# A change to a kernel

A Trainium2 kernel in Tile. Each change is traced through the code before it is run; then its result is given, and at the end why.

## The inputs

From the reference program:

~~~python
D_MODEL = 1024
BATCH = 1
SEQ = 512
DEPTH = 2
GRID_W = 64
CTX_LEN = 256
N_EVEN = (DEPTH + 1) // 2
N_ODD = DEPTH // 2
N_MOD = 6
POOL_WINDOWS = (2, 4, 8, 16)
POOL_GROUPS = len(POOL_WINDOWS)
D_POOL = D_MODEL // 2
POOL_GW = D_POOL // POOL_GROUPS
D_CONV = D_MODEL // 2
CONV_W = 31
AB_IN = D_POOL + 2 * D_CONV
AB_MIX = D_POOL + D_CONV
MLSTM_HEADS = 4
MLSTM_DH = D_MODEL // 8
D_MLSTM = MLSTM_HEADS * MLSTM_DH
MLSTM_CHUNK = 128
N_GATE = 4 * MLSTM_HEADS
ATT_QH = 8
ATT_KVH = 2
ATT_DH = D_MODEL // 16
ATT_GROUP = ATT_QH // ATT_KVH
ATT_BLOCK = 128
ROPE_THETA = 10000.0
ROPE_F = ATT_DH // 4
CD_SPLITS = (D_MLSTM, D_MLSTM, D_MLSTM, D_MLSTM, N_GATE, ATT_QH * ATT_DH, ATT_KVH * ATT_DH, ATT_KVH * ATT_DH)
CD_IN = sum(CD_SPLITS)
CD_CUTS = tuple(sum(CD_SPLITS[:i + 1]) for i in range(len(CD_SPLITS) - 1))
CD_MIX = D_MLSTM + ATT_QH * ATT_DH
PEER_HEADS = 8
PEER_NKEYS = 128
PEER_N = PEER_NKEYS * PEER_NKEYS
PEER_TOPK = 16
PEER_DKEY = 256
PEER_BLOCK = 128
~~~

The reference program's inputs, by name, type and shape:

~~~text
x: float32 [1, 512, 1024]
c: float32 [1, 1024]
ctx: float32 [1, 256, 1024]
c_ctx: float32 [1024]
mod_w: float32 [2, 1024, 6144]
mod_b: float32 [2, 6144]
ln_g: float32 [2, 2, 1024]
ln_b: float32 [2, 2, 1024]
ab_w_in: float32 [1, 1024, 1536]
pool_w: float32 [1, 4, 128, 128]
pool_ls: float32 [1, 512]
conv_w: float32 [1, 31, 512]
conv_b: float32 [1, 512]
conv_ln_g: float32 [1, 512]
conv_ln_b: float32 [1, 512]
ab_w_out: float32 [1, 1024, 1024]
cd_w_in: float32 [1, 1024, 2832]
mlstm_gate_b: float32 [1, 4, 4]
mlstm_norm_g: float32 [1, 512]
q_norm_g: float32 [1, 64]
k_norm_g: float32 [1, 64]
cd_w_out: float32 [1, 1024, 1024]
peer_w_q: float32 [2, 1024, 2048]
peer_keys: float32 [2, 2, 128, 128]
peer_u: float32 [2, 16384, 1024]
peer_v: float32 [2, 16384, 1024]
~~~

## The kernel

This version passes the check below. Parts that the changes do not touch are left out, as marked.

~~~python
import math
from contextlib import ExitStack, contextmanager, nullcontext
import numpy as np
import concourse.bass as bass
import concourse.tile as tile
from concourse import mybir
F32 = mybir.dt.float32
F32R = mybir.dt.float32r
BF16 = mybir.dt.bfloat16
I32 = mybir.dt.int32
U32 = mybir.dt.uint32
AF = mybir.ActivationFunctionType
OP = mybir.AluOpType
AX = mybir.AxisListType
P = 128
D = 1024
KB = D // P
NLAT, NCTX = 4, 2
NTOK = (NLAT + NCTX) * P
# ... lines 20 to 22 left out
HEADS = 8
TOPK = 16
NCHUNK = 128
GRP = 4
GG = 8
V_ORDER = (("w_lo", "w", "v_raw", "w_hi", "v_hi", "v_lo"), ("w", "v_hi", "v_raw", "w_hi", "w_lo", "v_lo"))
TG = 16
# ... lines 30 to 36 left out
RB = (4, 5)
AQ = 0
LG = (1, 0)
LAGS = (3, 4, 5, 6)
PA = (6, 12)
TM = (5, 5)
QL = (2, 2)
LM = (2, 4, 6, 8, 10, 12)
MQ = 1
XB = 3
MO = 1
# ... lines 48 to 53 stand in the diff
CONV_W = 31
ROPE_F = 16
class Tracked:
    def __init__(self, engine):
        self.engine, self.last = engine, None
    def matmul(self, *args, **kw):
        self.last = self.engine.matmul(*args, **kw)
        return self.last
    def transpose(self, *args, **kw):
        self.last = self.engine.transpose(*args, **kw)
        return self.last
def kernel_body(tc, a, out):
    nc = tc.nc
    V, S, G, PE, SP = nc.vector, nc.scalar, nc.gpsimd, Tracked(nc.tensor), nc.sync
# ... lines 68 to 76 stand in the diff
    def bcast(ap, n):
        return bass.AP(tensor=ap.tensor, offset=ap.offset, ap=[[0, P], [1, n]])
    kp = pool(ctx, "consts")
    dr = pool(ctx, "scratch", 1, DRAM)
    NL = NLAT * P
    def kt(shape, name, dt=F32):
        return kp.tile(shape, dt, name=name)
    small = kt([P, a["smalls"].shape[1]], "small")
    SP.dma_start(small, a["smalls"])
    off = [0]
    def part(*shape):
        n = int(np.prod(shape))
# ... lines 89 to 97 left out
    iota, row = kt([P, P], "iota"), kt([P, 1], "row")
    G.iota(iota, pattern=[[1, P]], base=0, channel_multiplier=0, allow_small_or_imprecise_dtypes=True)
    G.iota(row, pattern=[[1, 1]], base=0, channel_multiplier=1, allow_small_or_imprecise_dtypes=True)
    ident = kt([P, P], "ident")
    V.tensor_scalar(ident, iota, row, None, op0=OP.is_equal)
    iota16 = kt([P, TOPK], "iota16", BF16)
# ... lines 104 to 106 left out
    class Operand:
        class Cols:
            def __init__(self, parts):
                self.parts = parts
            def __getitem__(self, at):
                p, k, sl = at
                for c0, part in reversed(self.parts):
                    if sl.start >= c0:
                        return part[p, k, sl.start - c0:sl.stop - c0]
        def __init__(self, n, name, cut=None):
            self.stack = ExitStack()
            self.pool = p = pool(self.stack, name, side="right")
            self.bounds = [(0, n)] if cut is None else [(0, cut), (cut, n)]
            self.hi, self.lo = ([(c0, p.tile([P, KB, c1 - c0], F32R, name=f"{name}{z}{c0}")) for c0, c1 in self.bounds]
                                for z in "hl")
            self.hi, self.lo = (v[0][1] if cut is None else self.Cols(v) for v in (self.hi, self.lo))
            self.name = name
        def fill(self, b, src):
            for c0, c1 in self.bounds:
                split(self.hi[:, b, c0:c1], self.lo[:, b, c0:c1], src[:, c0:c1])
        def freed(self):
# ... lines 128 to 133 stand in the diff
    anchor, loaded, copied = [None], [None], [None]
    scT = kt([P, KB, 2], "scT")
    S.activation(scT, cT, AF.Silu)
    modT = [kt([P, 48, 2], f"modT{l}") for l in range(2)]
    mrow = [kt([P, P], f"mrow{i}") for i in range(2)]
    mcount = [0]
    for r in mrow:
        G.memset(r, 0.0)
    def mod_piece(l, j, w, pp, tag="small", bufs=2, after=None, queue=SP):
        nb = KB // len(w)
        ps = pp.tile([P, P], F32, name="modp", tag=tag, bufs=bufs)
        for k in range(KB):
            if k % nb == 0:
# ... lines 147 to 152 left out
        row = mrow[mcount[0] % 2]
        pt = pp.tile([P, P], F32, name="modt", tag=tag, bufs=bufs)
# ... lines 155 to 158 left out
        pt = pt.rearrange("p (g r) -> p g r", r=32)[:, :, :2]
# ... lines 160 to 163 left out
    def gate_rows(dst, l, blk, s, wp, pp, tag="small", bufs=2):
        for h in range(2):
            ps = pp.tile([P, 512], F32, name="gps", tag=tag, bufs=bufs)
            for b in range(4):
                dg = wp.tile([P, P], F32, name="gdiag", bufs=2)
                V.tensor_scalar(dg, ident, modT[l][:, blk + 4 * h + b, s:s + 1], None, op0=OP.mult)
                PE.matmul(ps[:, b * P:(b + 1) * P], ones, dg, start=True, stop=True)
            S.copy(dst[:, h * 512:(h + 1) * 512], ps)
    def rstd_of(r, var, eps, wp, shape, tag, bufs=2):
# ... lines 173 to 177 left out
        V.tensor_tensor(q, r, r, op=OP.mult)
        V.tensor_tensor(q, q, s, op=OP.mult)
        V.tensor_scalar(q, q, -0.5, 1.5, op0=OP.mult, op1=OP.add)
        V.tensor_tensor(r, r, q, op=OP.mult)
    def like(v, shape_of):
        return v if len(shape_of.shape) == len(v.shape) else v.rearrange("p (b n) -> p b n", n=P)
    def resid_norm(y, xsrc, gb, wp, bufs=2, tp=None, tmp=None, xb=2, cut=1):
        tp = tp or wp
        xt = tp.tile([P, D], F32, name="rl_x", bufs=xb)
        SP.dma_start(xt, xsrc)
        tmp = wp.tile([P, D], F32, name="rl_tmp", tag="rl_tmp", bufs=bufs) if tmp is None else tmp
# ... lines 189 to 202 left out
    def resid_ln(y, xsrc, dst, gb, lg, lb, wp, xo=None, bufs=2, tp=None, xb=2, cut=1):
        xt, tmp, mean, r = resid_norm(y, xsrc, gb, wp, bufs, tp, None, xb, cut)
        halves = [slice(h * D // cut, (h + 1) * D // cut) for h in range(cut)]
        for sl in halves:
            V.scalar_tensor_tensor(tmp[:, sl], tmp[:, sl], mean, lg[:, sl], op0=OP.subtract, op1=OP.mult)
        xo = xt if xo is None else xo
        for h, sl in enumerate(halves):
            V.scalar_tensor_tensor(xo[:, sl], tmp[:, sl], r, lb[:, sl], op0=OP.mult, op1=OP.add)
            (S if h else SP).dma_start(dst[:, sl], xo[:, sl])
    def normed(y, xsrc, gb, wp, bufs=2, tp=None, tmp=None, xb=2, cut=1):
        xt, tmp, mean, r = resid_norm(y, xsrc, gb, wp, bufs, tp, tmp, xb, cut)
        nb = wp.tile([P, 1], F32, name="rl_nb", bufs=2)
# ... lines 215 to 225 left out
    def affine(xn, dst, lg, lb, queue=SP):
        V.tensor_tensor(xn, xn, lg, op=OP.mult)
        V.tensor_tensor(xn, xn, lb, op=OP.add)
# ... lines 229 to 237 left out
    def split(hi, lo, src):
        copied[0] = S.copy(hi, src)
        return V.tensor_tensor(lo, src, hi.bitcast(F32), op=OP.subtract)
# ... lines 241 to 247 left out
    def chunk_parts(wp, bufs=2, tag="c"):
        return [wp.tile([P, KB, P], F32R, name=f"c_{z}", tag=f"{tag}_{z}", bufs=bufs) for z in ("hi", "lo")]
    def load_chunk(src, wp, bufs=2, tag="c", rbufs=3, parts=()):
        raw = wp.tile([P, KB, P], F32, name="c_raw", tag=tag + "_raw", bufs=rbufs)
        loaded[0] = SP.dma_start(raw, src)
        wh, wl = parts.pop() if parts else chunk_parts(wp, bufs, tag)
        anchor[0] = split(wh, wl, raw)
        return wh, wl
    def turn(hf, ps, xt, t, scale, shift, all_act=False, b0=0):
        s = 0 if t < NLAT else 1
        n = ps.shape[1]
        for i in range(n):
            b = b0 + i
            PE.transpose(ps[:, i], xt[:, b] if len(xt.shape) == 3 else xt[:, b * P:(b + 1) * P], ident)
        for i in range(n):
            b = b0 + i
            m, c = scale[:, b, s:s + 1], shift[:, b, s:s + 1]
            if i < n // 2 and not all_act:
                V.tensor_scalar(hf[:, b], ps[:, i], m, c, op0=OP.mult, op1=OP.add)
            else:
                S.activation(hf[:, b], ps[:, i], AF.Identity, bias=c, scale=m)
# ... lines 269 to 286 stand in the diff
        for s, g in enumerate(gb):
            gate_rows(g, l, 16, s, wp, pp, *small)
        lg = wp.tile([P, D], F32, name="lg")
        lb = wp.tile([P, D], F32, name="lb")
# ... lines 291 to 299 stand in the diff
            if hf is not None:
                parts_of(op, t, hf)
            affine(xn, x_d[2 * l][t], lg, lb, G)
        for t in ORDER[l]:
            yield t
# ... lines 305 to 320 stand in the diff
                    finish(*held)
            held = t, xn, None, None
        t, xn = held[:2]
# ... lines 324 to 335 stand in the diff
        wl = wp.tile([P, KB, D], F32R, name="wol")
        for k in range(KB):
            raw = rp.tile([P, D], F32, name="wo_raw", tag=tag, bufs=2)
            SP.dma_start(raw, src[k * P:(k + 1) * P])
            split(wh[:, k], wl[:, k], raw)
# ... lines 341 to 347 stand in the diff
    def mixer0(gt):
        with ExitStack() as es:
            xp = pool(es, "m0x")
            ec = ExitStack()
            cp = pool(ec, "m0c")
            e3 = ExitStack()
            ppS = pool(e3, "m0psS", 1, PSUM)
            ppB = pool(e3, "m0psB", 1, PSUM)
            e4 = ExitStack()
            wp = pool(e4, "m0w")
            ea = ExitStack()
            mw = pool(ea, "m0mod", side="right")
# ... lines 360 to 367 left out
            for k in range(KB):
                xt = wp.tile([P, NTOK], F32, name="xt", bufs=4)
# ... lines 370 to 376 left out
            def zchunk(m):
                wh, wl = load_chunk(a["ab_w_in"][m], wp, 2, "c", 2)
# ... lines 379 to 516 left out
            for g in range(4):
                sq = wp.tile([P, NTOK], F32, name="csq", bufs=2)
                for c0, o, ln in segs:
                    V.tensor_tensor(cacc[:, g, c0:c0 + ln], cacc[:, g, c0:c0 + ln], rs[:, o:o + ln], op=OP.mult)
                    S.activation(sq[:, o:o + ln], cacc[:, g, c0:c0 + ln], AF.Silu, bias=conv_lb[:, g:g + 1],
                                 scale=conv_g[:, g:g + 1])
                op.fill(4 + g, sq)
            e5.close()
            e3.close()
            xsrc = a["x_tok"].rearrange("(t p) d -> t p d", p=P)
            wp = pool(es, "po")
            pp = pool(es, "po_ps", 1, PSUM)
            def wops():
# ... lines 530 to 536 stand in the diff
    def cd_weights(wp, w0, n):
        raw = wp.tile([P, KB, 272], F32, name="t_raw", bufs=2)
        SP.dma_start(raw[:, :, :n], a["cd_w_tok"].rearrange("(b p) n -> p b n", p=P)[:, :, w0:w0 + n])
        wh = wp.tile([P, KB, 272], F32R, name="t_hi", bufs=2)
        wl = wp.tile([P, KB, 272], F32R, name="t_lo", bufs=2)
        split(wh[:, :, :n], wl[:, :, :n], raw[:, :, :n])
        return wh, wl
    def peer(op, l, gt, xdst):
        dense, gath = DENSE[l], GATH[l]
        nd, ng = len(dense), len(gath)
        n = nd * P
        ntg = n // TG
        KEPT = NCHUNK - KEEP[l]
        A_d = dr.tile([NCHUNK // GRP, P, GRP, n], F32, name=f"A_d{l}")
        G_d = dr.tile([P, ntg, P, TG], F32, name=f"G_d{l}")
        ps_, evg = ExitStack(), ExitStack()
        gp = pool(ps_, "gth")
        gate = [gp.tile([P, P], F32, name=f"g_gate{i}") for i in range(ng)]
        idx = [gp.tile([P, P], I32, name=f"g_idx{i}") for i in range(ng)]
        act = gp.tile([P, P], F32, name="g_act")
        pgt = [gp.tile([P, D], F32, name=f"pg{s}") for s in range(2 if l == 0 else 1)]
        def gather(i):
            acc, h = gt["acc"][:, i], gt["h"][:, i]
            for tab in range(2):
                for s in range(P):
                    row = gp.tile([P, D], F32, name="g_row", bufs=6)
                    G.indirect_dma_start(out=row, out_offset=None, in_=a[f"peer_{'uv'[tab]}{l}"],
                                         in_offset=bass.IndirectOffsetOnAxis(ap=idx[i][:, s:s + 1], axis=0))
                    w = act[:, s:s + 1]
                    if tab == 0:
                        V.scalar_tensor_tensor(row, row, 1.0, h, op0=OP.mult, op1=OP.mult, accum_out=w)
                    elif s == 0:
                        V.tensor_scalar(acc, row, w, None, op0=OP.mult)
                    else:
                        V.scalar_tensor_tensor(acc, row, w, acc, op0=OP.mult, op1=OP.add)
                    yield
                if tab == 0:
                    S.activation(act, act, AF.Gelu)
                    V.tensor_tensor(act, act, gate[i], op=OP.mult)
        def gathers():
            for i in range(ng):
                yield from gather(i)
        gq = gathers()
        state = {"g": 0}
# ... lines 581 to 590 left out
            qts = [cw.tile([P, 512], F32, name="qT", tag="at", bufs=2)]
            keys = wp.tile([P, 2, P], F32, name="keys")
            SP.dma_start(keys, a["keysT"][l])
            sv = wp.tile([P, nd + ng, 16, TOPK], F32, name="sv")
            sib = wp.tile([P, nd + ng, 16, TOPK], BF16, name="sib")
            def scores(m, ps, tiles):
                nt = len(tiles)
                qT = qts.pop() if qts else cw.tile([P, 512], F32, name="qT", tag="at", bufs=2)
                S.copy(qT[:, :nt * P], ps)
                ps2 = pp.tile([P, 4, P], F32, name="scps", tag="misc", bufs=4)
                si = wp.tile([P, 4, TOPK], U32, name="si", bufs=2)
                for i in range(nt):
                    PE.matmul(ps2[:, i], qT[:, i * P:(i + 1) * P], keys[:, m % 2], start=True, stop=True)
                for i, t in enumerate(tiles):
                    src = ps2[:, i]
                    s2 = wp.tile([P, P], F32, name="s2", bufs=2)
                    V.max(sv[:, t, m, 0:8], src)
                    V.max_index(si[:, i, 0:8], sv[:, t, m, 0:8], src)
                    V.match_replace(s2, sv[:, t, m, 0:8], src, NEG)
                    V.max(sv[:, t, m, 8:16], s2)
                    V.max_index(si[:, i, 8:16], sv[:, t, m, 8:16], s2)
                V.tensor_copy(sib[:, tiles[0]:tiles[0] + nt, m], si[:, :nt])
# ... lines 613 to 674 left out
                pt = pp.tile([P, 3, P], F32, name="ijps", tag="misc", bufs=4)
                for i in range(3):
                    PE.transpose(pt[:, i], fl[:, i], ident)
                tr = wp.tile([P, 3, P], F32, name="ijT", bufs=2)
# ... lines 679 to 685 left out
                    stg = wp.tile([P, P, TG], F32, name="stage", bufs=2)
                    for b in range(TG // W8):
                        n0 = g * TG + b * W8
                        o1 = wp.tile([P, W8, P], F32, name="o1", bufs=2)
                        o2 = wp.tile([P, W8, P], F32, name="o2", bufs=2)
# ... lines 691 to 697 left out
                        pg = pp.tile([P, W8, P], F32, name="gps", tag="misc", bufs=4)
# ... lines 699 to 728 left out
                    vp["gg"].append(vp["pool"].tile([P, ntg, GG, TG], F32, name="gg", bufs=2))
# ... lines 730 to 784 left out
                ps = pp.tile([P, 512], F32, name="ups", bufs=3)
# ... lines 786 to 790 left out
                at = cw.tile([P, 512], F32, name="at", bufs=2)
# ... lines 792 to 797 left out
                ps = pp.tile([P, 512], F32, name="ups", bufs=3)
# ... lines 799 to 817 left out
                ps = pp.tile([P, 512], F32, name="ups", bufs=3)
# ... lines 819 to 842 left out
        g0 = state["g"]
        with ExitStack() as es:
# ... lines 845 to 847 left out
            lg = lp.tile([P, D], F32, name="lg")
            lb = lp.tile([P, D], F32, name="lb")
# ... lines 850 to 875 left out
                           (nd - 1, 1): lambda: turned_tile(gath[0], 0, gt["acc"][:, 0], plain),
                           (nd - 1, 3): lambda: turned_tile(gath[1], 1, gt["acc"][:, 1], plain)}
# ... lines 878 to 895 left out
            with ExitStack() as e2:
# ... lines 897 to 902 left out
                for turn_, c in enumerate([*first, *range(0, KEPT, GRP)]):
# ... lines 904 to 911 left out
                        tl = {z: wp.tile([P, *sz], dt, name=z, bufs=b) for z, sz, dt, b in kinds if z != "v_raw" or i % 2 == 0}
# ... lines 913 to 927 left out
                    def mm(t, i, halves=(0, 1)):
                        vh, vl, wh, wl = ops[i]
                        sl = slice(t * P, (t + 1) * P)
                        for j, (s, m) in enumerate(((wh, vh), (wh, vl), (wl, vh))):
                            for h in halves:
                                PE.matmul(res[t][:, h * 512:(h + 1) * 512], s[:, sl], m[:, h * 512:(h + 1) * 512],
                                          start=done + i == 0 and j == 0, stop=done + i == NCHUNK - 1 and j == 2)
# ... lines 935 to 943 left out
                    else:
                        last(mm)
            evg.close()
            nxt = None
            if l == 0:
                pre = ExitStack()
                wp = pool(pre, "m1w", side="right")
                with behind_norm():
                    ready = [cd_weights(wp, *CD_FIRST[i]) for i in range(2)]
                nxt = Operand(NTOK, "opb"), pre, wp, ready
                for t, hf in turned:
                    low = parts_of(nxt[0], t, hf)
                with tc.issue_after(low.ins):
                    for f in state["store"]:
# ... lines 958 to 963 stand in the diff
        order = ((4, 5, 0, 1, 2, 3), (5, 4, 3, 2, 1, 0))
        with ExitStack() as es:
            ap = pool(es, "m1a")
            em = ExitStack()
            am = pool(em, "m1m")
            ks = am.tile([P, 6, 512], F32, name="ks")
            vx = am.tile([P, 6, H4, P + 1], F32, name="vx")
            so = [gt["h" if t > 1 else "acc"][:, 0, t % 2 * 512:t % 2 * 512 + 512] for t in range(NLAT)]
            gkv = ap.tile([P, 6, 272], F32, name="gkv")
            qT = am.tile([P, H4, NL], F32, name="mqT")
            aq = ap.tile([P, 8, NL], F32R, name="aq")
# ... lines 975 to 983 left out
            sh = [P, 6, H4]
# ... lines 985 to 987 left out
            with ExitStack() as e2:
                pr = pool(e2, "m1p")
                pp = pool(e2, "m1_ps", 1, PSUM)
# ... lines 991 to 1166 left out
                for m in range(H4):
                    wh, wl = load_chunk(a["cd_w_q"][m], wp, 2, "t", 2)
                    ps = pp.tile([P, NL], F32, name="qps", tag="tps", bufs=5)
                    mm_chunk(ps, wh, wl, op.hi, op.lo, NL)
                    S.copy(qT[:, m], ps)
                    if m % 2:
                        mod()
                for q_ in later + gates:
                    for _ in q_:
                        pass
                later.clear()
                group("v", 0, 512, 256)
                mod()
                group("v", 256, 768, 256)
                group("o", 0, 1024, 256)
# ... lines 1182 to 1188 stand in the diff
                SM = [wp.tile([P, NLAT, 2, 2, P], F32, name=f"sm{d}") for d in range(2)]
                pp = pool(e2, "m1b_ps", 1, PSUM)
                e4 = ExitStack()
                pm = pool(e4, "m1b_pm", 1, PSUM)
                mix = wa.tile([P, NLAT, D], F32, name="mix")
                hs = wp.tile([P, NLAT, 512], F32, name="hs")
                ng = wp.tile([P, 512], F32, name="normg")
                SP.dma_start(ng, bcast(a["norm_g"], 512))
                C = [[wp.tile([P, H4, P + 1], F32, name=f"C{d}{z}") for z in range(2)] for d in range(2)]
                seen = set()
                def wide(name):
                    return pp.tile([P, D], F32, name=name, tag="asps", bufs=2)
# ... lines 1201 to 1302 left out
                        live[t, kv] = (pp.tile([P, 4, DH], F32, name="po", bufs=1),
                                       wa.tile([P, 4, 1], F32, name="asum", bufs=2))
# ... lines 1305 to 1324 left out
                def att_sum(i):
                    t, kv, j = flat[i]
                    pT = live.pop(i)
                    po, sm = live[t, kv]
                    for k in range(6):
                        PE.matmul(po[:, j], pT[:, k], gkv[:, k, 144 + kv * DH:144 + (kv + 1) * DH], start=k == 0, stop=k == 5)
                    if j == 3:
                        V.reciprocal(sm, sm)
                        c0 = 512 + 4 * kv * DH
                        V.tensor_tensor(mix[:, t, c0:c0 + 4 * DH].rearrange("p (h d) -> p h d", d=DH),
                                        po, sm.to_broadcast([P, 4, DH]), op=OP.mult)
                def mix_T(t, half):
                    sl = slice(t * P, (t + 1) * P)
                    ps = state["quad"](4)
# ... lines 1339 to 1345 stand in the diff
                    for i in range(n + 2):
                        if i < n:
                            att_scores(i)
                            yield
                        if 1 <= i <= n:
                            att_turn(i - 1)
                            yield
                        if i >= 2:
                            att_sum(i - 2)
                            yield
                            if i % 8 == 1:
                                yield from mixed(flat[i - 2][0])
# ... lines 1358 to 1367 left out
                halves = []
# ... lines 1369 to 1381 left out
                def fill(n=1):
                    for _ in range(n):
                        step(todo)
# ... lines 1385 to 1389 left out
                while step(mk) != "end":
                    fill()
                rounds = 0
                while scans:
                    for gen in list(scans):
                        if step(gen) == "end":
                            scans.remove(gen)
                        rounds += 1
                        fill(UB[rounds % len(UB)])
                state["scans"] = 0
                em.close()
                e4.close()
                wo = pool(es, "m1wo")
# ... lines 1403 to 1409 stand in the diff
                def wops():
                    return pj.tile([P, D], F32, name="wops", bufs=1) if busy else wide("wops")
# ... lines 1412 to 1418 stand in the diff
                    mix_T(t, 0)
                    ready.add(t)
                    fill(2)
                while busy:
                    busy = step(todo) != "end"
                    count += 1
                    for _ in range(PW[1 + count % (len(PW) - 1)]):
                        if need is None or need in ready:
                            need = step(proj)
                for _ in proj:
                    pass
        return op
    with ExitStack() as es:
        gt = gather_state(0, es)
        op = mixer0(gt)
        nxt = peer(op, 0, gt, x_d[1])
# ... lines 1435 to 1441 stand in the diff
    return np.ascontiguousarray(w.reshape(KB, P, m // P, P).transpose(2, 1, 0, 3))
def host(inp):
    f = {k: np.asarray(v) for k, v in inp.items()}
    x = np.concatenate([f["x"][0], f["ctx"][0]], 0)
    o = {"x_tok": np.ascontiguousarray(x),
         "xT": np.ascontiguousarray(x.T.reshape(KB, P, NTOK).transpose(1, 0, 2))}
    cc = np.stack([f["c"][0], f["c_ctx"]], -1)
    def cols(v):
        return v.reshape(-1, P).T
    sm = [cc.reshape(KB, P, 2).transpose(1, 0, 2).reshape(P, -1),
          f["mod_b"].reshape(2, 48, P).transpose(2, 0, 1).reshape(P, -1),
          cols(f["pool_ls"][0]),
          f["conv_w"][0].reshape(CONV_W, 4, P).transpose(2, 1, 0).reshape(P, -1),
# ... lines 1455 to 1457 left out
    o["smalls"] = np.ascontiguousarray(np.concatenate(sm, 1))
    o["mod_w"] = np.ascontiguousarray(f["mod_w"].reshape(2, KB, P, 12, 512).transpose(0, 3, 2, 1, 4))
    o["ln_g"], o["ln_b"] = f["ln_g"], f["ln_b"]
    o["ab_w_in"] = chunks(f["ab_w_in"][0])
    o["pool_w"] = np.ascontiguousarray(f["pool_w"][0].transpose(1, 0, 2))
    pinv = np.ones((4, 776), np.float32)
    for g in range(4):
        h = 1 << g
        for o0, n in ((0, 512), (520, 256)):
            t = np.arange(n)
            pinv[g, o0:o0 + n] = np.float32(1) / (np.clip(t + h, 0, n) - np.clip(t - h, 0, n)).astype(np.float32)
    o["pinv"] = pinv
# ... lines 1470 to 1478 stand in the diff
        [w[:, 512:2048], w[:, 2064:2576], w[:, 2048:2064], w[:, 2576:]], 1))
    o["gate_b"] = np.ascontiguousarray(f["mlstm_gate_b"][0].reshape(16))
    o["norm_g"], o["qn_g"], o["kn_g"] = f["mlstm_norm_g"][0], f["q_norm_g"][0], f["k_norm_g"][0]
    o["cd_w_out"] = f["cd_w_out"][0]
    t = np.arange(NLAT * P)
    fr = (np.float32(10000.0) ** (-np.arange(ROPE_F, dtype=np.float32) / np.float32(ROPE_F))).astype(np.float32)
    ang = [(v.astype(np.float32)[:, None] * fr).astype(np.float32) for v in (t // 64, t % 64)]
    cos = np.concatenate([np.cos(g) for g in ang for _ in range(2)], 1)
    sin = np.concatenate([z * np.sin(g) for g in ang for z in (-1, 1)], 1)
    o["rope"] = np.stack([cos, sin]).astype(np.float32)
# ... lines 1489 to 1501 left out
~~~

## The check

Each version is built for the chip and then run in the instruction-level simulator with its race detector on. The run must end, and the outputs must be finite and agree with the reference within bounds. A version can fail by a data race, a semaphore race, a deadlock, NaN or inf, wrong values, a read of memory that it has not written, or a refusal by the build. The simulator fills memory that was never written with NaN and refuses most reads of bytes that still belong to an earlier tile. Tile gives a tile its slot at its first write; tiles of one tag take their slots in the order in which the code first writes them, while other ready work may be reordered; a deadlock over slots is found when the kernel is built. The race detector takes semaphore waits and drains, with what follows from them, as order. Queue order serves between TensorE's matmuls and transposes, except in the row-tile case below; on another engine it does not order a compute instruction's write after an earlier compute instruction's read, whatever the distance. It also counts as data races, when nothing orders them, two engines on one PSUM bank and 32-partition quadrant, reads included; two matmuls from different row tiles of one tiling mode into one bank and quadrant; and two Pool instructions in which different Q7 cores both read or both write the same 16 partitions, the cores being counted from each operand's start partition. A wait on an engine's compute instruction covers its earlier compute instructions. Most reads of SBUF or PSUM bytes last written under another tensor's name are refused, padding included.

## Change 1, to the kernel above

~~~diff
--- before.py
+++ after.py
@@ -48,6 +48,10 @@
 PW = (0, 1)
 KEEP = (8, 8)
 GD = (100, 100)
+ROWS = 6
+LAG_G = 2
+RING = 15
+FRONT_SHARE = 1.2
 COST = {"build": (1.03, .73, .85), "gather": (1.15, 1.46, 0), "cand": (1.14, 0, 0), "top": (1.0, 0, 0), "top2": (.67, 0, 0),
         "eq": (1.2, 0, 0), "tree": (.8, 0, 0), "gates": (1.0, 0, .6), "none": (0, 0, 0)}
 NEG = -3.0e38
@@ -68,9 +72,9 @@
     ctx = ExitStack()
     PSUM = bass.MemoryType.PSUM
     DRAM = bass.MemoryType.DRAM
-    DENSE = ([0, 1, 2, 3], [0, 1, 2])
-    GATH = ([4, 5], [3])
-    ORDER = ([4, 5, 0, 1, 2, 3], [3, 0, 1, 2])
+    DENSE = ([0, 1, 2, 3], [0, 1])
+    GATH = ([4, 5], [3, 2])
+    ORDER = ([4, 5, 0, 1, 2, 3], [3, 2, 0, 1])
     def pool(stack, name, bufs=1, space=None, side="left"):
         return stack.enter_context(tc.tile_pool(name=name, bufs=bufs, space=space, reuse_waits="tile") if space
                                    else tc.tile_pool(name=name, bufs=bufs, side=side, reuse_waits="tile"))
@@ -128,6 +132,17 @@
             c0, c1 = self.bounds[1]
             return [self.pool.tile([P, KB, c1 - c0], F32, name=f"{self.name}{z}f", tag=f"{self.name}{z}{c0}")[:, :, :P]
                     for z in "hl"]
+        def close(self):
+            self.stack.close()
+    class Whole:
+        def __init__(self, n, name):
+            self.stack = ExitStack()
+            self.pool = pool(self.stack, name, side="right")
+            self.t = self.pool.tile([P, KB, n], F32, name=name)
+        def room(self, shape, name):
+            return self.pool.tile(shape, F32, name=name)
+        def cols(self, t):
+            return self.t[:, :, t * P:(t + 1) * P]
         def close(self):
             self.stack.close()
     x_d = [dr.tile([NTOK // P, P, D], F32, name=f"x_d{i}") for i in range(3)]
@@ -269,18 +284,19 @@
     def parts_of(op, t, hf):
         sl = slice(t * P, (t + 1) * P)
         return split(op.hi[:, :, sl], op.lo[:, :, sl], hf)
-    def peer_hT(l, t, xt, mod, gt, wp, wide, n):
+    def peer_hT(op, l, t, xt, mod, gt, wp, wide, n):
         dense = t in DENSE[l]
-        hf = (wp.tile([P, KB, P], F32, name="hf", bufs=2 - l) if dense else
+        hf = (op.cols(t) if l else wp.tile([P, KB, P], F32, name="hf", bufs=2) if dense else
               gt["acc"][:, GATH[l].index(t)].rearrange("p (b n) -> p b n", n=P))
         for b0 in range(0, KB, n):
             turn(hf, wide(n), xt, t, *mod, b0=b0)
-            yield hf if dense else None
+            yield hf if dense and l == 0 else None
         for b0 in range(0, 0 if dense else KB, n):
             ps = wide(n)
             for b in range(n):
                 PE.transpose(ps[:, b], hf[:, b0 + b], ident)
-            S.copy(gt["h"][:, GATH[l].index(t), b0 * P:(b0 + n) * P], ps.rearrange("p b n -> p (b n)"))
+            h = gt["hs"][GATH[l].index(t)] if l else gt["h"][:, GATH[l].index(t)]
+            S.copy(h[:, b0 * P:(b0 + n) * P], ps.rearrange("p b n -> p (b n)"))
             yield None
     def proj_rows(l, wp, pp, small):
         gb = [wp.tile([P, D], F32, name=f"gb{s}") for s in range(2 if l == 0 else 1)]
@@ -291,9 +307,10 @@
         SP.dma_start(lg, bcast(a["ln_g"][l, 0], D))
         SP.dma_start(lb, bcast(a["ln_b"][l, 0], D))
         return gb, lg, lb
-    def proj_out(op, l, wh, wl, xsrc, gt, wp, rows, wops, turned, nb, lags):
+    def proj_out(op, l, wts, xsrc, gt, wp, rows, wops, turned, nb, lags):
         gb, lg, lb = rows
         mod, held = fold(2 * l, l, 24, 32), None
+        pairs = [(op.t, wts[0])] if l else [(op.hi, wts[0]), (op.hi, wts[1]), (op.lo, wts[0])]
         def finish(t, xn, q, hf):
             for hf_ in q:
                 hf = hf_ or hf
@@ -305,16 +322,15 @@
             ps = wops()
             sl = slice(t * P, (t + 1) * P)
             for k in range(KB):
-                for m, w, first, last in ((op.hi, wh, k == 0, False), (op.hi, wl, False, False),
-                                          (op.lo, wh, False, k == KB - 1)):
+                for i, (m, w) in enumerate(pairs):
                     for h in range(2):
                         PE.matmul(ps[:, h * 512:(h + 1) * 512], m[:, k, sl], w[:, k, h * 512:(h + 1) * 512],
-                                  start=first, stop=last)
+                                  start=k + i == 0, stop=(k, i) == (KB - 1, len(pairs) - 1))
                 if held is not None and k in lags:
-                    q = held[2] or peer_hT(l, *held[:2], mod, gt, wp, turned, nb)
+                    q = held[2] or peer_hT(op, l, *held[:2], mod, gt, wp, turned, nb)
                     held = *held[:2], q, next(q, None) or held[3]
                 yield None
-            spare = op.freed() if t == ORDER[l][-1] else [None]
+            spare = [None] if t != ORDER[l][-1] else [gt["acc"][:, 0]] if l else op.freed()
             xn = normed(ps, xsrc[t], gb[0 if t < NLAT else 1], wp, 2, xb=2 - l, tmp=spare[0])
             if held is not None:
                 with behind_norm():
@@ -324,12 +340,14 @@
         with behind_norm():
             V.tensor_tensor(xn, xn, like(lg, xn), op=OP.mult)
             V.tensor_tensor(xn, xn, like(lb, xn), op=OP.add)
-            G.dma_start(x_d[2 * l][t].rearrange("p (b n) -> p b n", n=P), xn)
+            G.dma_start(x_d[2 * l][t] if l else x_d[2 * l][t].rearrange("p (b n) -> p b n", n=P), xn)
         def tail(pp):
+            hf = op.cols(t) if l else spare[1]
             for b0 in range(0, KB, 4):
-                turn(spare[1], pp.tile([P, 4, P], F32, name="hps", tag="misc", bufs=4), xn, t,
+                turn(hf, pp.tile([P, 4, P], F32, name="hps", tag="misc", bufs=4), xn, t,
                      modT[l][:, 32:40], modT[l][:, 24:32], b0=b0)
-            parts_of(op, t, spare[1])
+            if l == 0:
+                parts_of(op, t, hf)
         op.tail = tail
     def load_wout(src, wp, rp, tag="wo_raw"):
         wh = wp.tile([P, KB, D], F32R, name="woh")
@@ -341,7 +359,7 @@
         return wh, wl
     def gather_state(l, stack):
         gp = pool(stack, f"gt{l}")
-        ng = len(GATH[l])
+        ng = 1 if l else len(GATH[l])
         return {"pool": gp, "acc": gp.tile([P, ng, D], F32, name="g_acc"),
                 "h": gp.tile([P, ng, D], F32, name="g_h")}
     LATE = [(0, 10), (0, 11)] + [(1, j) for j in range(4)]
@@ -530,7 +548,7 @@
                 return pp.tile([P, D], F32, name="wops", bufs=2)
             def hps(n):
                 return pp.tile([P, n, P], F32, name="hps", bufs=2)
-            for _ in proj_out(op, 0, *wts, xsrc, gt, wp, proj_rows(0, wp, pp, ("hps", 2)), wops, hps, KB, (5, 7)):
+            for _ in proj_out(op, 0, wts, xsrc, gt, wp, proj_rows(0, wp, pp, ("hps", 2)), wops, hps, KB, (5, 7)):
                 pass
         return op
     CD_FIRST = ((2048, 272), (1536, 256))
@@ -958,6 +976,316 @@
                         f()
         ps_.close()
         return nxt
+    def peer_streams(op, l, gt, xdst):
+        dense, gath = DENSE[l], GATH[l]
+        nd, ng = len(dense), len(gath)
+        n, nr = nd * P, (nd + ng - 1) * P
+        ntg = n // TG
+        G_d = dr.tile([P, NCHUNK // GG, ntg, GG, TG], F32, name=f"G_d{l}")
+        es, ef = ExitStack(), ExitStack()
+        gp = pool(es, "ps_g")
+        gate = [gp.tile([P, P], F32, name=f"g_gate{i}") for i in range(ng)]
+        idx = [gp.tile([P, P], I32, name=f"g_idx{i}") for i in range(ng)]
+        pg = gp.tile([P, D], F32, name="pg")
+        accs = [gt["acc"][:, 0], *(gp.tile([P, D], F32, name=f"g_acc{i}") for i in range(1, ng))]
+        wp = pool(ef, "ps_f")
+        pp = pool(ef, "ps_fps", 1, PSUM)
+        keys = wp.tile([P, 2, P], F32, name="keys")
+        SP.dma_start(keys, a["keysT"][l])
+        iotab = wp.tile([P, P], BF16, name="iotab")
+        V.tensor_copy(iotab, iota)
+        sv = wp.tile([P, nd + ng, 16, TOPK], F32, name="sv")
+        sib = wp.tile([P, nd + ng, 16, TOPK], BF16, name="sib")
+        def scores(m, ps, tiles):
+            nt = len(tiles)
+            qT = wp.tile([P, nr], F32, name="qT", bufs=2)[:, :nt * P]
+            S.copy(qT, ps)
+            ps2 = pp.tile([P, 4, P], F32, name="scps", tag="misc", bufs=4)
+            for i in range(nt):
+                PE.matmul(ps2[:, i], qT[:, i * P:(i + 1) * P], keys[:, m % 2], start=True, stop=True)
+            for i, t in enumerate(tiles):
+                src = ps2[:, i]
+                si = wp.tile([P, TOPK], U32, name="si", bufs=2)
+                s2 = wp.tile([P, P], F32, name="s2", bufs=2)
+                V.max(sv[:, t, m, 0:8], src)
+                V.max_index(si[:, 0:8], sv[:, t, m, 0:8], src)
+                V.match_replace(s2, sv[:, t, m, 0:8], src, NEG)
+                V.max(sv[:, t, m, 8:16], s2)
+                V.max_index(si[:, 8:16], sv[:, t, m, 8:16], s2)
+                V.tensor_copy(sib[:, t, m], si)
+                yield "score"
+        chosen = {}
+        def select(t):
+            top = wp.tile([P, HEADS, TOPK], F32, name="top", bufs=2)
+            pos = wp.tile([P, HEADS, TOPK], U32, name="pos", bufs=2)
+            v4 = sv[:, t].rearrange("p (h s) k -> p h s k", s=2)
+            s4 = sib[:, t].rearrange("p (h s) k -> p h s k", s=2)
+            HB = HEADS // 2
+            sh4 = [P, HB, TOPK, TOPK]
+            ijg = wp.tile([P, 3, HEADS, TOPK], F32, name="ijg", bufs=2)
+            for h0 in (0, HB):
+                hs = slice(h0, h0 + HB)
+                cand = wp.tile(sh4, F32, name="cand", bufs=1)
+                V.tensor_tensor(cand, v4[:, hs, 0, :].unsqueeze(3).to_broadcast(sh4),
+                                v4[:, hs, 1, :].unsqueeze(2).to_broadcast(sh4), op=OP.add)
+                yield "cand"
+                for h in range(HB):
+                    src = cand[:, h].rearrange("p a b -> p (a b)")
+                    s2 = wp.tile([P, 256], F32, name="c2", bufs=1)
+                    V.max(top[:, h0 + h, 0:8], src)
+                    V.max_index(pos[:, h0 + h, 0:8], top[:, h0 + h, 0:8], src)
+                    V.match_replace(s2, top[:, h0 + h, 0:8], src, NEG)
+                    yield "top"
+                    V.max(top[:, h0 + h, 8:16], s2)
+                    V.max_index(pos[:, h0 + h, 8:16], top[:, h0 + h, 8:16], s2)
+                    yield "top2"
+                eqs = []
+                for s in range(2):
+                    pi = wp.tile([P, HB, TOPK], U32, name="pi", bufs=2)
+                    if s == 0:
+                        V.tensor_scalar(pi, pos[:, hs], 4, None, op0=OP.logical_shift_right)
+                    else:
+                        V.tensor_scalar(pi, pos[:, hs], 15, None, op0=OP.bitwise_and)
+                    eq = wp.tile(sh4, BF16, name="eq", bufs=2)
+                    S.copy(eq, pi.unsqueeze(3).to_broadcast(sh4))
+                    eqs.append(eq)
+                for s, eq in enumerate(eqs):
+                    V.tensor_tensor(eq, eq, iota16.unsqueeze(1).unsqueeze(1).to_broadcast(sh4), op=OP.is_equal)
+                    V.tensor_tensor(eq, eq, s4[:, hs, s, :].unsqueeze(2).to_broadcast(sh4), op=OP.mult)
+                    yield "eq"
+                    w = TOPK // 2
+                    while w > 1:
+                        V.tensor_tensor(eq[:, :, :, :w], eq[:, :, :, :w], eq[:, :, :, w:2 * w], op=OP.add)
+                        w //= 2
+                    V.tensor_tensor(ijg[:, s, hs].unsqueeze(3), eq[:, :, :, 0:1], eq[:, :, :, 1:2], op=OP.add)
+                    yield "tree"
+            e = wp.tile([P, HEADS, TOPK], F32, name="gexp", bufs=1)
+            V.tensor_tensor(e, top, top[:, :, 0:1].to_broadcast([P, HEADS, TOPK]), op=OP.subtract)
+            S.activation(e, e, AF.Exp)
+            sm = wp.tile([P, HEADS], F32, name="gsum", bufs=2)
+            V.tensor_reduce(sm, e, AX.X, OP.add)
+            V.reciprocal(sm, sm)
+            fl = ijg.rearrange("p s h k -> p s (h k)")
+            smb = sm.unsqueeze(2).to_broadcast([P, HEADS, TOPK])
+            if t in gath:
+                i = gath.index(t)
+                V.tensor_tensor(gate[i].rearrange("p (h k) -> p h k", k=TOPK), e, smb, op=OP.mult)
+                V.scalar_tensor_tensor(idx[i], fl[:, 0], float(P), fl[:, 1], op0=OP.mult, op1=OP.add)
+                yield "gates"
+                return
+            V.tensor_tensor(ijg[:, 2], e, smb, op=OP.mult)
+            V.tensor_scalar(ijg[:, 0], ijg[:, 0], -1.0, None, op0=OP.mult)
+            pt = pp.tile([P, 3, P], F32, name="ijps", tag="misc", bufs=4)
+            for i in range(3):
+                PE.transpose(pt[:, i], fl[:, i], ident)
+            tr = wp.tile([P, 3, P], F32, name="ijT", bufs=2)
+            S.copy(tr, pt)
+            jb = wp.tile([P, P], BF16, name="jT", bufs=2)
+            S.copy(jb, pt[:, 1])
+            chosen[t] = tr, jb
+            yield "gates"
+        W8, W4 = 4, 4
+        def build(t):
+            tr, jb = chosen.pop(t)
+            sh = [P, W8, P]
+            for g in range(P // TG):
+                stg = wp.tile([P, P, TG], F32, name="stage", bufs=2)
+                for b in range(TG // W8):
+                    n0 = g * TG + b * W8
+                    nb = slice(n0, n0 + W8)
+                    o1 = wp.tile(sh, F32, name="o1", bufs=2)
+                    oe = wp.tile(sh, BF16, name="oe", bufs=2)
+                    o2 = wp.tile(sh, F32, name="o2", bufs=2)
+                    for i in range(W8):
+                        S.activation(o1[:, i], iota, AF.Abs, bias=tr[:, 0, n0 + i:n0 + i + 1])
+                    S.activation(o1, o1, AF.Relu, bias=1.0, scale=-1.0)
+                    V.tensor_tensor(oe, iotab.unsqueeze(1).to_broadcast(sh), jb[:, nb].unsqueeze(2).to_broadcast(sh),
+                                    op=OP.is_equal)
+                    V.tensor_tensor(o2, oe, tr[:, 2, nb].unsqueeze(2).to_broadcast(sh), op=OP.mult)
+                    for i4 in range(0, W8, W4):
+                        pq = pp.tile([P, W4, P], F32, name="gps", tag="misc", bufs=4)
+                        for i in range(W4):
+                            PE.matmul(pq[:, i], o1[:, i4 + i], o2[:, i4 + i], start=True, stop=True)
+                        n1 = b * W8 + i4
+                        S.copy(stg[:, :, n1:n1 + W4].rearrange("p i n -> p n i"), pq)
+                    yield "build"
+                tg = (dense.index(t) * P) // TG + g
+                SP.dma_start(G_d[:, :, tg], stg.rearrange("p (q c) m -> p q (c m)", c=GG))
+        def gather(i):
+            acc, h = accs[i], gt["hs"][i]
+            late = []
+            def add(s, row, w):
+                if s == 0:
+                    V.tensor_scalar(acc, row[:, D:], w, None, op0=OP.mult)
+                else:
+                    V.scalar_tensor_tensor(acc, row[:, D:], w, acc, op0=OP.mult, op1=OP.add)
+            for s in range(P):
+                row = gp.tile([P, 2 * D], F32, name="g_row", bufs=ROWS)
+                G.indirect_dma_start(out=row, out_offset=None, in_=a[f"peer_uv{l}"],
+                                     in_offset=bass.IndirectOffsetOnAxis(ap=idx[i][:, s:s + 1], axis=0))
+                d, w = (gp.tile([P, 1], F32, name=f"g_{z}", bufs=4) for z in "dw")
+                V.scalar_tensor_tensor(row[:, :D], row[:, :D], 1.0, h, op0=OP.mult, op1=OP.mult, accum_out=d)
+                S.activation(d, d, AF.Gelu)
+                S.activation(w, d, AF.Copy, scale=gate[i][:, s:s + 1])
+                late.append((s, row, w))
+                if len(late) > LAG_G:
+                    add(*late.pop(0))
+                yield "slot"
+            for args in late:
+                add(*args)
+        clock = {"pe": 0.0, "dve": 0.0, "dma": 0.0}
+        PAY = {"score": (1.75, 0, .25), "cand": (1.14, 0, 0), "top": (1.25, 0, 0), "top2": (.85, 0, 0), "eq": (1.4, 0, 0),
+               "tree": (1.05, 0, 0), "gates": (1.0, 0, .6), "build": (2.0, 1.5, 1.8), "slot": (2.75, 2.65, 0)}
+        def pay(kind):
+            for z, v in zip(("dve", "dma", "pe"), PAY[kind]):
+                clock[z] += v
+        state = {"slots": 0, "front": 0.0}
+        def gathers():
+            for i in range(ng):
+                for kind in gather(i):
+                    state["slots"] += 1
+                    yield kind
+                state["gathered"] = i + 1
+        def choice():
+            yield from select(dense[0])
+            for t, u in zip(dense, [*dense[1:], gath[1]]):
+                gens = [build(t), select(u)]
+                while gens:
+                    for q in list(gens):
+                        kind = next(q, None)
+                        if kind is None:
+                            gens.remove(q)
+                        else:
+                            yield kind
+        state["gathered"] = 0
+        slots, front = [gathers()], []
+        def fill(pe, dma=0.0):
+            clock["pe"] += pe
+            clock["dma"] = max(clock["dma"], clock["pe"] - 12.0) + dma
+            clock["dve"] = max(clock["dve"], clock["pe"] - 12.0)
+            while clock["dve"] < clock["pe"]:
+                first = front and (state["front"] <= 0 or state["slots"] >= P or not slots)
+                if not (front or slots):
+                    break
+                kind = next((front if first else slots)[0], None)
+                if kind is None:
+                    (front if first else slots).clear()
+                    continue
+                pay(kind)
+                state["front"] += PAY[kind][0] * (1 if first else -FRONT_SHARE)
+        h1 = op.cols(gath[0])
+        held = {}
+        def query(m):
+            if m % 2 == 0:
+                held[0] = wp.tile([P, 2, KB, P], F32, name="q_raw", tag="stage", bufs=2)
+                SP.dma_start(held[0], a["peer_wq"][l, m:m + 2].rearrange("m p k n -> p m k n"))
+            return held[0][:, m % 2]
+        for m in range(16):
+            raw = query(m)
+            ps = pp.tile([P, 512], F32, name="ups", bufs=4)
+            for k in range(KB):
+                PE.matmul(ps[:, :P], raw[:, k], h1[:, k], start=k == 0, stop=k == KB - 1)
+            for _ in scores(m, ps[:, :P], gath[:1]):
+                pass
+            if m == 7:
+                op.tail(pp)
+        for _ in select(gath[0]):
+            pass
+        gate_rows(pg, l, 40, 0, wp, pp, "misc", 4)
+        rp = pool(es, "ps_r", side="right")
+        rest = [*dense, *gath[1:]]
+        clock["dve"] = clock["pe"] = clock["dma"] = 0.0
+        for m in range(16):
+            raw = query(m)
+            ps = pp.tile([P, 512], F32, name="ups", bufs=4)
+            for k in range(KB):
+                PE.matmul(ps[:, :nr], raw[:, k], op.t[:, k, :nr], start=k == 0, stop=k == KB - 1)
+            for kind in scores(m, ps[:, :nr], rest):
+                pay(kind)
+            fill(5.2, 1.3)
+        front.append(choice())
+        ring, u = [], 0
+        NP = NCHUNK // 2
+        def u_pair(pool_, tag, bufs):
+            nonlocal u
+            raw = rp.tile([P, 2, KB, P], F32, name="u_raw", bufs=3)
+            SP.dma_start(raw, a[f"uT{l}"][u])
+            ps = pool_.tile([P, 2, n], F32, name="ups", tag=tag, bufs=bufs)
+            for i in range(2):
+                for k in range(KB):
+                    PE.matmul(ps[:, i], raw[:, i, k], op.t[:, k, :n], start=k == 0, stop=k == KB - 1)
+            at = rp.tile([P, 2, n], F32, name="at", bufs=RING)
+            S.activation(at, ps, AF.Gelu)
+            ring.append(at)
+            u += 1
+            fill(6.95, 2.65)
+        while u < RING and front:
+            u_pair(pp, "ups", 4)
+        while front:
+            fill(7.0)
+        ef.close()
+        pp = pool(es, "ps_ps", 1, PSUM)
+        lp = pool(es, "ps_l")
+        vp = pool(es, "ps_v")
+        lg = lp.tile([P, D], F32, name="lg")
+        lb = lp.tile([P, D], F32, name="lb")
+        SP.dma_start(lg, bcast(a["ln_g"][l, 1], D))
+        SP.dma_start(lb, bcast(a["ln_b"][l, 1], D))
+        res = [pp.tile([P, D], F32, name=f"res{i}") for i in range(nd)]
+        vv = a[f"peer_v{l}"].rearrange("(i c) d -> i c d", c=NCHUNK)
+        gg = None
+        ended, tail = 0, []
+        def mm(ops, c, i, t, halves=(0, 1)):
+            w, v = ops
+            for h in halves:
+                PE.matmul(res[t][:, h * 512:(h + 1) * 512], w[:, i, t * P:(t + 1) * P], v[:, i, h * 512:(h + 1) * 512],
+                          start=c + i == 0, stop=c + i == NCHUNK - 1)
+        def out_of(t, y, g0=None, cut=1):
+            resid_ln(y, x_d[2 * l][t], xdst[t], pg, lg, lb, lp, xo=g0, bufs=2, tp=lp, xb=2, cut=cut)
+        for j in range(NP):
+            c = 2 * j
+            if c % GG == 0:
+                gg = vp.tile([P, ntg, GG, TG], F32, name="gg", bufs=2)
+                SP.dma_start(gg, G_d[:, c // GG])
+            v = vp.tile([P, 2, D], F32, name="v_raw", bufs=2)
+            SP.dma_start(v, vv[:, c:c + 2])
+            w = vp.tile([P, 2, n], F32, name="w", bufs=2)
+            if not ring:
+                u_pair(pp, "ups", 8 - 2 * nd)
+            at = ring.pop(0)
+            for i in range(2):
+                G.tensor_tensor(w[:, i].rearrange("p (t m) -> p t m", m=TG), at[:, i].rearrange("p (t m) -> p t m", m=TG),
+                                gg[:, :, c % GG + i], op=OP.mult)
+            ops = w, v
+            if j < NP - 2:
+                for i in range(2):
+                    for t in range(nd):
+                        mm(ops, c, i, t)
+            else:
+                tail.append((ops, c))
+            fill(6.85, 3.4)
+            if u < NP:
+                u_pair(pp, "ups", 8 - 2 * nd)
+            while ended < state["gathered"]:
+                y = accs[ended]
+                out_of(gath[ended], y, y)
+                ended += 1
+        for i_, t in enumerate(dense):
+            cut = 2 if i_ == nd - 1 else 1
+            for hs in ((0,), (1,)) if cut == 2 else ((0, 1),):
+                for ops, c in tail:
+                    for i in range(2):
+                        mm(ops, c, i, i_, hs)
+            out_of(t, res[i_], None, cut)
+            for q in slots:
+                for _ in q:
+                    pass
+            while ended < state["gathered"]:
+                y = accs[ended]
+                out_of(gath[ended], y, y)
+                ended += 1
+        es.close()
+        op.close()
     H4 = 4
     DH = 64
     def mixer1(op, pre, wp, ready, gt):
@@ -1182,7 +1510,8 @@
                 group("o", 256, 1280, 256)
             op.close()
             pre.close()
-            op = Operand(NL, "opc", len(DENSE[1]) * P)
+            op = Whole(NL, "opc")
+            gt["hs"] = [gt["h"][:, 0], op.room([P, D], "g_h1")]
             with ExitStack() as e2:
                 wp = pool(em, "m1b")
                 wa = pool(e2, "m1t", side="right")
@@ -1339,7 +1668,7 @@
                     for b in range(4):
                         PE.transpose(ps[:, b], mix[:, t, (4 * half + b) * P:(4 * half + b + 1) * P], ident)
                     b4 = slice(4 * half, 4 * half + 4)
-                    split(op.hi[:, b4, sl], op.lo[:, b4, sl], ps)
+                    (V.tensor_copy if half else S.copy)(op.t[:, b4, sl], ps)
                 ready, state = set(), {"scans": 2, "quad": lambda n: wide("asps")[:, :512].rearrange("p (b n) -> p b n", n=P)}
                 def heads():
                     n = len(flat)
@@ -1403,7 +1732,9 @@
                 po = pool(es, "po")
                 pj = pool(e2, "po_ps", 1, PSUM)
                 fill(PA[0])
-                wts = load_wout(a["cd_w_out"], wo, po, "rl_tmp")
+                wts = [wo.tile([P, KB, D], F32, name="wo")]
+                for k in range(KB):
+                    SP.dma_start(wts[0][:, k], a["cd_w_out"][k * P:(k + 1) * P])
                 fill(PA[1])
                 with tc.issue_after(PE.last.ins):
                     rows = proj_rows(1, po, pj, ("quad", 1))
@@ -1412,7 +1743,7 @@
                 def quad(n):
                     return pj.tile([P, n, P], F32, name="quad", bufs=1)
                 state["quad"] = quad
-                proj = proj_out(op, 1, *wts, x_d[1], gt, po, rows, wops, quad, 4, LAGS)
+                proj = proj_out(op, 1, wts, x_d[1], gt, po, rows, wops, quad, 4, LAGS)
                 need, count, busy = None, 0, True
                 fill(PW[0])
                 for t in halves:
@@ -1435,7 +1766,7 @@
     with ExitStack() as es:
         gt = gather_state(1, es)
         op = mixer1(*nxt, gt)
-        peer(op, 1, gt, out.rearrange("(t p) d -> t p d", p=P))
+        peer_streams(op, 1, gt, out.rearrange("(t p) d -> t p d", p=P))
     ctx.close()
 def chunks(w):
     k, m = w.shape
@@ -1470,9 +1801,11 @@
     o["ab_w_out"] = f["ab_w_out"][0]
     o["peer_wq"] = np.stack([chunks(f["peer_w_q"][l]) for l in range(2)])
     o["keysT"] = np.ascontiguousarray(f["peer_keys"].transpose(0, 3, 1, 2))
-    o["uT"] = np.ascontiguousarray(f["peer_u"].reshape(2, P, NCHUNK, KB, P).transpose(0, 2, 4, 3, 1))
-    for l in range(2):
-        o[f"peer_u{l}"], o[f"peer_v{l}"] = f["peer_u"][l], f["peer_v"][l]
+    uT = f["peer_u"].reshape(2, P, NCHUNK, KB, P).transpose(0, 2, 4, 3, 1)
+    o["uT"] = np.ascontiguousarray(uT[:1])
+    o["uT1"] = np.ascontiguousarray(uT[1].reshape(NCHUNK // 2, 2, P, KB, P).transpose(0, 2, 1, 3, 4))
+    o["peer_u0"], o["peer_v0"], o["peer_v1"] = f["peer_u"][0], f["peer_v"][0], f["peer_v"][1]
+    o["peer_uv1"] = np.concatenate([f["peer_u"][1], f["peer_v"][1]], 1)
     w = f["cd_w_in"][0]
     o["cd_w_q"] = chunks(w[:, :512])
     o["cd_w_tok"] = np.ascontiguousarray(np.concatenate(
~~~

### Trace

1. Hunks in order.
 - Constants: `ROWS = 6`, `LAG_G = 2`, `RING = 15`.
 - Layer 1 becomes dense [0,1], gathered [3,2], order [3,2,0,1].
 - `Whole`: one F32 tile [P,8,512] and a `room` tile.
 - `peer_hT`/`proj_out`: layer 1 writes the normed transpose into `op.cols(t)`, `h` into `gt["hs"]`, and takes `acc` as last scratch.
 - `gather_state`: one slot for layer 1.
 - `peer_streams`: new pools `ps_g`, `ps_f`, `ps_fps`, `ps_r`, `ps_ps`, `ps_l`, `ps_v`; DRAM `G_d1`.
 - `mixer1`: `Whole`, a plain copy in `mix_T`, F32 `wo`.
 - Host: `uT` cut to layer 0, `uT1`, `peer_uv1`.

2. Does writing `hf` over `op.cols(t)` destroy projection input? `mix_T` fills these columns and the projection of t reads them. `turn(hf, ...)` needs `xn`, which needs that tile's full sum in `ps`. No other tile reads these columns, and Tile tracks the reuse. The write is after the reads by data.

3. Who writes every column before `peer_streams` reads it? Order is 3,2,0,1. `held` lags one tile: tile 3 is turned during 2, 2 during 0, 0 during 1, and `finish` drains the remainder. Tile 1 is left to `op.tail(pp)`, called at m = 7 of the first query loop. That loop reads only `op.cols(gath[0])`, tile 3. The second loop reads `op.t[:, k, :nr]`, nr = 3·128 = 384, tiles 0, 1, 2, after the tail. Written in time.

4. `hs`: `[gt["h"][:, 0], op.room(...)]`, indexed by `GATH[1].index(t)`, so tile 3 fills `h` and tile 2 fills `g_h1`; both are filled in 4-block halves, b0 = 0 and 4. `h` and `acc` also hold the `so` rows; Tile orders the overwrite after their readers, under the same tile names. The last `xn` lies in `acc[:, 0]`, is 2-D, and `turn` accepts 2-D. The DMA to `x_d[2][t]` was made 2-D to match. The first `acc` write of `gather(0)` comes after `tail`, whose call precedes any `fill`. The hidden body of `normed` is taken to return the scratch, as `like(lg, xn)` implies.

5. PSUM. `ps_fps`: `ups` 4 banks ([P,512], and [P,2,256] = 512 fp32), `misc` 4 banks: 8. `ps_ps`: `res` 2×2 banks, `ups` with bufs 8−2·2 = 4: 8. In `u_pair`, group i = 0 stops before i = 1 starts in the same bank. A later `first_mm` clears bits and not data, as the Trainium skill's PSUM page says, so the first result stays. Each `res` half is its own bank: start only at c+i = 0, stop at 127.

6. `res` trips: j = 0 has c = 0; j = 30 has c = 60, with gg group 7 and lanes 4, 5; j = 62 and 63 go into `tail` with c = 124, 126. `w` and `v_raw` have two slots each, and both tail pairs occupy them with no later allocation. Each output tile runs 124 + 4 chunks. Complete.

7. Ring: at most 15 `at` tiles before the V phase. At j the oldest is popped, two Pool multiplies read it, then `u_pair` takes the next slot, which waits on those reads. The release precedes the need in code order. After u = 64 the ring just drains. If the front ended early the ring is shorter, and `if not ring` covers that.

8. Gather slots: at s, `late` holds s−2, s−1, s, then s−2 is added. Row s+6 reuses row s, whose last reader was emitted at s+2. `g_w` has 4 slots with at most 3 live. No cycle. `state["slots"] >= P` forces the front first, so `gather(1)` cannot start until `choice`, ending with `select(gath[1])`, has set `idx[1]`. In the 16 query trips before `front.append`, each fill covers about 5.95 of PE time against 5.25 of DVE already paid, so few slots are issued, far below 128. Closed.

9. Front order: select(0); build(0) with select(1); build(1) with select(2). `chosen` entries exist before the matching build runs, and `ijT`/`jT` have two slots for two live tiles.

10. Values. `ijg[:, 0]` is negated for dense tiles, so Abs(iota − i) then Relu(1 − x) is the one-hot. j and slot indices stay at most 127, exact in BF16. The tree halves 8, 4, 2, then a last add of two; only one term is nonzero. The chunk is j, the row is i: `stg[i, j, n]`, `uT1[u]` as [d, 2, kb, i], and `vv[i, c]` all agree with expert i·128 + c. `peer_uv1` rows are u then v, matching `row[:, :D]` and `row[:, D:]`.

11. `G_d` write: `G_d[:, :, tg]` is [128,16,8,16] and the source is [128,16,128]. Is a 4-D against 3-D operand refused? Element counts agree, 16,384 each per half of eight, that is 2048 per partition on both sides. Correction: 16·8·16 = 2048 and 16·128 = 2048 is the whole count; the "halves" wording is void. The destination's last two dims are contiguous (steps 16 and 1), so both walk the same order and the data lands right. Whether the builder demands equal shapes is not printed, and the Trainium skill does not say; this stays open. tg runs 0..15, so every byte `gg` loads is written, and Tile orders the DRAM reads after.

12. Operand rules. `G.tensor_tensor` has only SBUF operands, all starting at partition 0, so each Q7 core keeps its own partitions. `S.activation(w, d, AF.Copy, scale=gate...)` is a scale pointer; the Trainium skill's ScalarE page lists scale as an immediate or [128,1] pointer. The indirect row is [P, 2048] from a [16384, 2048] table. `mix_T` reads PSUM from S or V, both legal.

13. Space in bytes. Right: op 16384 + 4096, `u_raw` 24576, `at` 30720 = 75776. Left: `gt1` 8192; `ps_g` 2048 + 4096 + 4096 + 49152 + about 256 = 59648. Subtotal 143616. Front `ps_f` is about 58304, giving 201920. End phase: `lg`/`lb` 8192, `rl_x` 8192, `rl_tmp` 8192, `gg` 16384, `v_raw` 16384, `w` 4096 = 61440, giving 205056. The limit is about 208 KiB, leaving about 7,700 for constants and small statistics. Printed constants (`iota`, `ident`, `ones`, `modT`, `mrow`, `small` and others) come to roughly 5 KB. It is tight but fits on printed lines; hidden constants prevent an exact total. `mixer1` shrinks, since `wo` is one F32 tile and the operand is no longer doubled.

14. Pool closing: `ef` closes `ps_fps` and `ps_f`, the top left pool and the only PSUM one; `ps_r` is on the right, so the order holds. `es.close()` precedes `op.close()`, with `ps_r` above `opc`. `slots` uses only `ps_g` tiles afterwards.

15. Weighing: no certain fault was found. The open points are both build matters: the unequal ranks of the `G_d` DMA and the narrow space. The riskiest new access is the reuse of `op.t` columns, closed by the dependence of `xn` on the finished `ps`. The forecast is that the version passes.

Verdict before the run: it passes the check (chance of passing: 70 in 100).

### Result

The version passed the check. It also gave the right result on a Trainium2 chip.

## Why change 1 passed

A near version read memory that it had not written, or went out of bounds:

~~~text
RuntimeError: Attempt to read data for sbuf tensor sv_23458 (id: 3257) accessed memory that's potentially conflicting with
  - wo_22863 (line 1734, 
~~~

From that version to this one:

~~~diff
--- before.py
+++ after.py
@@ -1159,5 +1159,5 @@
                             yield kind
         state["gathered"] = 0
-        slots, front = [gathers()], [choice()]
+        slots, front = [gathers()], []
         def fill(pe, dma=0.0):
             clock["pe"] += pe
@@ -1204,4 +1204,5 @@
                 pay(kind)
             fill(5.2, 1.3)
+        front.append(choice())
         ring, u = [], 0
         NP = NCHUNK // 2
~~~

The query loop calls `fill` before all scores exist. In this version `slots, front = [gathers()], []` leaves the front empty there, so `first` is falsy and only gather slots run. Those need `idx[0]` and `gate[0]`, which `for _ in select(gath[0])` has already set. `front.append(choice())` stands after all 16 trips, so `select` of the tiles in `rest` is traced only once `scores` has written their `sv` and `sib` for every m.

With `[choice()]` in place from the start, trip m = 0 pays three scores: 3 × 1.75 = 5.25 on the vector clock, against 5.2 + 0.75 = 5.95 on the other. `state["front"]` is 0, so the front goes first. `select(dense[0])` then forms `cand` for heads 0 to 3 from m = 0 to 7 of `sv[:, t]`, of which only m = 0 is written for that tile.

The near run's message names `sv` against an older `wo`, which fits this read; the reading instruction is not named, so `cand` is the likely one. The rule, that a read must follow the writes of its bytes, comes from the checker's description and the message; the order comes from the code.

The trace in hindsight. The forecast was right, but the trace closed the nearest risk only in part. Step 8 counted the loop correctly (5.95 against 5.25) and noted the trips before `front.append`, yet tested only `idx[1]`; step 9 checked `chosen` and not who wrote `sv` before `select` reads it.

Step 13's sums are right: the printed tiles of `ps_f` come to 58304, with the two `gdiag` slots that `gate_rows` takes from `wp`, giving 201920, and the later phase, 205056, is the larger. Step 14 is too narrow in "`slots` uses only `ps_g` tiles afterwards": `gather` also reads `gt["hs"]` and writes `gt["acc"][:, 0]`, which lie in the `gt1` and `opc` pools; both stay open past `ef.close()`, so its conclusion holds.

The pass settles the two open doubts, the unequal ranks of the `G_d` write and the space. Step 4 rested on the left-out body of `normed`, and step 13 on a guess for the constants.

To carry over. Where generators are drained by a cost clock inside a loop, check on the first trip that can drain one that every byte it reads has already been written by earlier code, not only that its indices and slots exist.
